# A change to a kernel

A Trainium2 kernel in Tile. Each change is traced through the code before it is run; then its result is given, and at the end why.

## The inputs

From the reference program:

~~~python
D_MODEL = 2048
BATCH = 1
SEQ = 256
DEPTH = 1
N_META = 16
N_HEADS = 8
N_KV_HEADS = 2
HEAD_DIM = 128
ATTN_WIDTH = N_HEADS * HEAD_DIM
KV_WIDTH = N_KV_HEADS * HEAD_DIM
N_IDX_HEADS = 16
IDX_DIM = 64
TOPK_MAX = 256
CONV_WIDTH = D_MODEL // 2
CONV_K = 3
D_FF = 5632
ROPE_THETA = 500000.0
ROT_DIV = 4
Q_BLOCK = 128
EPS = 1e-6
kernel_name = "hybrid_dsa_shortconv_macaron_block"
SPLITS = [ATTN_WIDTH, KV_WIDTH, KV_WIDTH, N_IDX_HEADS * IDX_DIM, IDX_DIM, N_IDX_HEADS,
          CONV_WIDTH, CONV_WIDTH, CONV_WIDTH, D_MODEL, D_MODEL]
IN_COLS = int(sum(SPLITS))
SPLIT_POINTS = [int(v) for v in np.cumsum(SPLITS)[:-1]]
_drawn_inputs = setup_inputs
def setup_inputs(seed: int = 0) -> dict:
    key = jax.random.key(seed)
    ks = jax.random.split(key, 20)
    f32 = jnp.float32
    def w(k, shape, fan_in):
        return jax.random.normal(k, shape, f32) * (fan_in ** -0.5)
    def gain(k, shape):
        return 1.0 + 0.02 * jax.random.normal(k, shape, f32)
    L = DEPTH
    return {
        "x": jax.random.normal(ks[0], (BATCH, SEQ, D_MODEL), f32),
        "meta_tokens": jax.random.normal(ks[1], (N_META, D_MODEL), f32),
        "ffn1_norm_g": gain(ks[2], (L, D_MODEL)),
        "ffn1_w_gate": w(ks[3], (L, D_MODEL, D_FF), D_MODEL),
        "ffn1_w_up": w(ks[4], (L, D_MODEL, D_FF), D_MODEL),
        "ffn1_w_down": w(ks[5], (L, D_FF, D_MODEL), D_FF),
        "mix_norm_g": gain(ks[6], (L, D_MODEL)),
        "w_in": w(ks[7], (L, D_MODEL, IN_COLS), D_MODEL),
        "q_norm_g": gain(ks[8], (L, HEAD_DIM)),
        "k_norm_g": gain(ks[9], (L, HEAD_DIM)),
        "conv_w": w(ks[10], (L, CONV_K, CONV_WIDTH), CONV_K),
        "conv_b": 0.01 * jax.random.normal(ks[11], (L, CONV_WIDTH), f32),
        "w_attn_branch": w(ks[12], (L, ATTN_WIDTH, D_MODEL), ATTN_WIDTH),
        "w_conv_branch": w(ks[13], (L, CONV_WIDTH, D_MODEL), CONV_WIDTH),
        "w_out": w(ks[14], (L, D_MODEL, D_MODEL), D_MODEL),
        "ffn2_norm_g": gain(ks[15], (L, D_MODEL)),
        "ffn2_w_gate": w(ks[16], (L, D_MODEL, D_FF), D_MODEL),
        "ffn2_w_up": w(ks[17], (L, D_MODEL, D_FF), D_MODEL),
        "ffn2_w_down": w(ks[18], (L, D_FF, D_MODEL), D_FF),
    }
def setup_inputs(seed=0):
    import zlib
    import numpy as np
    out = dict(_drawn_inputs(seed))
    spreads = {}
    factors = {'ffn1_norm_g': 4.243,
     'q_norm_g': 84.061,
     'k_norm_g': 27.85,
     'conv_b': 48.138,
     'ffn2_norm_g': 7.819}
    for name, (base, spread) in spreads.items():
        noise = np.random.default_rng([zlib.crc32(name.encode()), seed]).standard_normal(out[name].shape)
        drawn = base * np.exp(spread * noise) if base else spread * noise
        out[name] = __import__('jax').numpy.asarray(drawn.astype(out[name].dtype))
    for name, factor in factors.items():
        out[name] = (out[name] * factor).astype(out[name].dtype)
    return out
~~~

## The kernel

This version passes the check below. Parts that the changes do not touch are left out, as marked.

~~~python
from contextlib import ExitStack
import numpy as np
import concourse.bass as bass
import concourse.tile as tile
from concourse import mybir
from concourse._compat import with_exitstack
F32 = mybir.dt.float32
F32R = mybir.dt.float32r
AF = mybir.ActivationFunctionType
ALU = mybir.AluOpType
AX = mybir.AxisListType
P = 128
D = 2048
KD = D // P
# ... lines 15 to 17 left out
GROUPS = 6, 5
SEQ = 256
META = 16
T = META + SEQ
H = 8
# ... lines 23 to 26 left out
CW = 1024
KC = CW // P
# ... lines 29 to 39 left out
SIDE = [None, slice(0, META + P), slice(META + P, META + P + T)]
BOTH = META + P + T
NKW = DI + HI
SMALL = 3 * KD + 3 * KC + KC + 2 * HD
ROPE = 2 * 16 + 2 * 8
MM_BUFS = 4
RAW_BUFS = 3
SPLIT_BUFS = 4
AHEAD = 3
MORE = 0
MORE_RAW = 1
WARM = 4, 4, 1
LINE = 64
PITCH = 5 * LINE
LATER = LINE - META
SUB = 1024
HALF = 512
# ... lines 57 to 67 stand in the diff
RAW = 2048
LAG = dict(
    spread=(0, 0, 1, 1), gather=(0, 0, 0), silu=(1, 1), times=(1,), turn=(1, 1), move=4, hi=(28, 33),
    lo=(28, 33), last_times=(1,), last_turn=(5, 5, 8, 10), last_split=12, half=(3, 3), drain=(2, 4, 3),
    act_combos=(4, 12, 19, 32), factors=(7, 10, 12), out=(1, 1, 5, 17), act_split=(9, 14, 25, 33),
    below=(12, 17, 22, 30, 34), below_split=(15, 20, 30, 34, 35), fifth=(22, 25), late_below=(0, 5),
    late_split=(0, 6),
)
def order(n, mixed):
    out, i = [], 0
    while i < n:
        if i not in mixed:
            out += [(i, "0"), (i, "1")]
        else:
            out += [(i, x) for x in "ABCD"]
        i += 1
    return out
def down_mixed(g, d):
    return sorted((*DOWN_MIXED[GROUPS[g]], *(LAST_MORE if g and d else ())))
class Stream:
    def __init__(self, nc, raw_pool, split_pool):
        self.nc, self.raw_pool, self.split_pool = nc, raw_pool, split_pool
        self.loads, self.subs = [], []
        self.raw, self.ready = {}, {}
        self.n_loaded = self.n_split = self.at = 0
        self.blocks, self.waiting, self.steps = [], [], []
        self.first = []
        self.kept, self.done = 0, set()
        self.more, self.turn, self.ahead = [], 0, AHEAD
        self.more_raw, self.n_raw = [], 0
    def add(self, src, n, width, cuts=()):
        per = min(SUB // width, SUB // P)
        g = len(self.loads)
        self.loads.append((src, n * width, cuts))
        at = [0, *cuts, n] if cuts else [*range(0, n, per), n]
        for a, b in zip(at, at[1:]):
            view = lambda a=a, b=b: self.raw[g][:, a * width : b * width]
            self.subs.append((view, b - a, width, (g,) if b == n else ()))
    def add_part(self, name, src, made=None):
        def load(x):
            self.loads.append((x, x.shape[1], ()))
            return len(self.loads) - 1
        if name in "0A":
            self.own = load(src if name == "0" else src[:, HALF:]), name == "A" and load(made)
        g = self.own[name in "CD"]
        a, b = {"0": (0, 2), "1": (2, 4), "A": (0, 2), "B": (2, 3), "C": (0, 2), "D": (2, 4)}[name]
        self.subs.append((lambda: self.raw[g][:, a * HALF : b * HALF], b - a, HALF, (g,) if name in "1BD" else ()))
    def load_one(self, between=(), queues=()):
        src, n, cuts = self.loads[self.n_loaded]
        self.n_raw = (self.n_raw + 1) % (RAW_BUFS + len(self.more_raw))
        raw = self.more_raw[0] if self.more_raw and not self.n_raw else self.raw_pool.tile([P, RAW], F32, name="raw")
        at = [0, *(c * P for c in cuts), n]
        for a, b in zip(at, at[1:]):
            (queues.pop(0) if queues else self.nc.sync).dma_start(raw[:, a:b], src[:, a:b])
            if between:
                between.pop(0)()
        self.raw[self.n_loaded] = raw
# ... lines 125 to 132 left out
    def split(self, upto):
        nc = self.nc
        while self.n_split < min(upto, len(self.subs)):
# ... lines 136 to 139 left out
            hi, lo = self.place()
# ... lines 141 to 150 left out
    def place(self):
        if self.more:
            self.turn = (self.turn + 1) % (SPLIT_BUFS + len(self.more))
            if self.turn < len(self.more):
                return self.more[self.turn]
        return [self.split_pool.tile([P, SUB], F32R, name=n) for n in ("whi", "wlo")]
    def put(self, fn, slot):
        (self.waiting if slot % 2 else self.first).append((self.at + slot // 2, fn))
    def later(self, fn, lag=1, least=0):
        self.waiting.append((max(self.at + lag - 1, least), fn))
    def early(self, fn, lag=1, least=0):
        self.first.append((max(self.at + lag - 1, least), fn))
# ... lines 163 to 208 left out
):
    nc = tc.nc
    const = ctx.enter_context(tc.tile_pool(name="const", bufs=1))
    raw_pool = ctx.enter_context(tc.tile_pool(name="rawp", bufs=RAW_BUFS))
    split_pool = ctx.enter_context(tc.tile_pool(name="splitp", bufs=SPLIT_BUFS))
    tmp = ctx.enter_context(tc.tile_pool(name="tmp", bufs=2))
    psum = ctx.enter_context(tc.tile_pool(name="psum", bufs=MM_BUFS, space=bass.MemoryType.PSUM))
    ctx.enter_context(tc.manual_schedule())
    st = Stream(nc, raw_pool, split_pool)
    def chunks(src, i0, i1, width=P):
        for i in range(i0, i1):
            st.add(src[i], RAW // width, width)
    st.add(wgu1[0], RAW // P, P, (4, 8, 12))
    st.add(wgu1[1], RAW // P, P, (4, 8))
# ... lines 223 to 230 left out
    chunks(wcv, 0, 3 * KC)
# ... lines 232 to 235 left out
    made = []
    scratch = ctx.enter_context(tc.tile_pool(name="scratch", bufs=1, space=bass.MemoryType.DRAM))
    for g, n in enumerate(GROUPS):
        for f in range(n):
            now = sorted((*MIXED, *(FIFTH,) * ((g, f) in FIVE))) if gu else FIRST_MIXED
            sums = {i: scratch.tile([P, RAW], F32, name=f"made{gu + i}") for i in now}
            made += [(wgu2[gu + i], x) for i, x in sums.items()]
# ... lines 243 to 245 left out
        for d in (0, 2):
            now = down_mixed(g, d)
            sums = {i: scratch.tile([P, RAW], F32, name=f"sums{down + i}") for i in now}
            made += [(wd2[down + i], x) for i, x in sums.items()]
# ... lines 250 to 269 left out
    tmp.tile([P, 48], F32, name="fill", bufs=1)
# ... lines 271 to 288 left out
    st.later(tables, 16)
    o = 3 * KD
    gains = [first[:, :KD]] + [small[:, i * KD : (i + 1) * KD] for i in (1, 2)]
    cw = small[:, o : o + 3 * KC].rearrange("p (c k) -> p c k", k=3)
    cb = small[:, o + 3 * KC : o + 4 * KC]
    gq = small[:, o + 4 * KC : o + 4 * KC + HD]
    gk = small[:, o + 4 * KC + HD : o + 4 * KC + 2 * HD]
    def mm_tile(name="mm"):
        return psum.tile([P, 512], F32, name=name, tag="mm")
    def aux_tile(name="aux"):
        return psum.tile([P, 2, 512], F32, name=name, tag="aux", bufs=2)
# ... lines 300 to 313 left out
    def pair(ps, whi, wlo, x, first, last):
        nc.tensor.matmul(ps.rearrange("p (a t) -> p a t", a=2), whi, x, start=first, stop=False)
        nc.tensor.matmul(ps[:, :SEQ], wlo, x[:, 0, :], start=False, stop=last)
# ... lines 317 to 320 left out
    def tokens(ps_of, x, n):
        k = 0
        while k < n:
            blocks = [st.next()] + st.rest()
            for j, ps in ps_of.items():
                for i, (whi, wlo) in enumerate(blocks):
# ... lines 327 to 335 left out
    def quads(c, m, x, mixed, n, after_mixed, tail=False):
# ... lines 337 to 339 left out
        for i, name in order(n, mixed):
# ... lines 341 to 347 left out
            else:
# ... lines 349 to 352 left out
                unit = [(*p, b) for b, p in enumerate(unit[name])]
            plan.append((unit, i == max(mixed) and name == "D"))
        flat = [id(p[0]) for unit, _ in plan for p in unit]
        at = 0
# ... lines 357 to 368 left out
    def joined(out, ps):
        u = tmp.tile([P, T], F32, name="u", tag="sq")[:, :SEQ]
        nc.scalar.activation(u, ps[:, SEQ:], AF.Copy)
        nc.vector.tensor_add(out, ps[:, :SEQ], u)
    def add_to(x, ps, scale, pairs):
        n = x.shape[1]
        nc.vector.scalar_tensor_tensor(x, ps[:, :n], scale, x, op0=ALU.mult, op1=ALU.add)
        if pairs:
            u = tmp.tile([P, T], F32, name="u", tag="sq")[:, :SEQ]
            nc.scalar.activation(u, ps[:, SEQ:], AF.Copy, scale=scale)
            nc.vector.tensor_add(x, x, u)
    def split_into(hi, lo, src):
        nc.scalar.activation(hi, src, AF.Copy)
        nc.vector.tensor_sub(lo, src, hi.bitcast(F32))
    def parts(at):
        return (lambda k, c0=0, c1=T: act[:, k, 0, at + c0 : at + c1]), (
            lambda k, c0=0, c1=T: act[:, k, 1, at + c0 : at + c1]
        )
    def next_act(d, gain, c0, at, by_vector=False):
# ... lines 388 to 395 left out
    def square(d, c0):
        x = h[:, d, c0:]
        to = ssq[d % 2][:, c0:]
        sq = to if d < 2 else tmp.tile([P, T], F32, name="sq")[:, c0:]
        nc.scalar.activation(sq, x, AF.Square)
        if d > 1:
            nc.vector.tensor_add(to, to, sq)
    def rsqrt(dst, src, shape, scale, view=lambda x: x):
        n, m = shape
        v, y, z = (view(tmp.tile([P, T], F32, name=f"rs_{i}", bufs=1)[:n, :m]) for i in "vyz")
        def root():
            nc.vector.tensor_scalar(v, src, scale, EPS, op0=ALU.mult, op1=ALU.add)
# ... lines 408 to 415 left out
    def turned(dst, src, rows, cols):
        nc.vector.transpose(dst[rows * 32 : rows * 32 + 32], src[cols * 32 : cols * 32 + 32])
    def norm(row, lag, cols=False):
        box = {}
# ... lines 420 to 428 left out
            box[0][1]()
            if cols:
                nc.vector.tensor_mul(R2, R, R)
                turned(rcol[:, 0], R[:, :32], 0, 0)
                for q in range(4):
                    turned(
                        rcol[:, 1:3], R[:, META:].rearrange("p (j r b) -> p r j b", r=4, b=32)[:, q], q, q
                    )
        st.later(total, lag)
        st.early(across, lag + 1)
        st.later(lambda: box[0][0](), lag + 1)
        st.later(inverse, lag + 2)
    def start_tiles(two, n, xhi, xlo):
        four = [two[i // 2][:, i % 2, :] for i in range(4)]
        for k in range(KD):
            for ps in four:
# ... lines 445 to 454 stand in the diff
        def sums(n):
            b12, b11, b22, b21 = (box["x"][:, i * HALF : (i + 1) * HALF] for i in range(4))
            to, a, b, op = (
                (b22, b22, b12, "sub"), (b12, b12, b11, "sub"), (b11, b22, b11, "add"), (b21, b21, b11, "sub")
            )[n]
            getattr(nc.vector, f"tensor_{op}")(to, a, b)
        st.later(load, 1, at)
        for n in range(4):
            st.later(lambda n=n: sums(n), 1, at + every + n)
        st.later(lambda: nc.gpsimd.dma_start(to, box["x"]), 1, at + every + 4)
    def ffn_features():
        n = T
        xhi, xlo = parts(LATER)
        with tc.tile_pool(name="ffn1", bufs=2, reuse_waits="tile") as fp:
            mid = fp.tile([P, FHALF, 2, PITCH], F32R, name="mid", bufs=1)
            i_hi, i_lo = (mid[:, :, i, PITCH - n :] for i in range(2))
            def gate(pg, box):
                box["t"] = fp.tile([P, n], F32, name="t")
                nc.vector.tensor_mul(box["t"], pg[:, :n], R)
            def silu(box):
                box["s"] = fp.tile([P, n], F32, name="s")
                nc.scalar.activation(box["s"], box["t"], AF.Silu)
            def times(pu, box):
                box["v"] = fp.tile([P, n], F32, name="v")
# ... lines 479 to 485 stand in the diff
            for c in range(2):
                for f in range(FHALF):
                    box = {}
                    side = int(c == 0 and f < 2)
                    if side:
                        if f == 0:
                            four = start_tiles(two, n, xhi, xlo)
                        pg, pu = four[2 * f : 2 * f + 2]
                    else:
                        pg, pu = mm_tile("pg"), mm_tile("pu")
                        fmajor(pg[:, :n], xhi, xlo, KD)
                    st.later(lambda pg=pg, box=box: gate(pg, box), 1, least)
                    st.later(lambda box=box: silu(box), 2, least + 1)
                    if not side:
                        fmajor(pu[:, :n], xhi, xlo, KD)
                    st.later(lambda pu=pu, box=box: times(pu, box), 1 + side, least + 1)
                    st.later(lambda f=f, box=box: split_into(i_hi[:, f, :], i_lo[:, f, :], box["v"]), 2 + side, least + 1)
                for d in range(KD):
                    pd = mm_tile("pd")
                    fmajor(pd[:, :n], lambda k: i_hi[:, k, :], lambda k: i_lo[:, k, :], FHALF)
                    st.later(lambda d=d, pd=pd: add_to(h[:, d], pd, 0.5, False))
                    if c == 1:
                        st.later(lambda d=d: (next_act(d, gains[1], 0, LATER), square(d, 0)), 2)
# ... lines 509 to 520 left out
    def move_blocks(x):
        hold = scratch.tile([P, 4, 2, P], F32, name="hold", bufs=2)
# ... lines 523 to 528 left out
    def ffn_tokens():
        with ExitStack() as pools:
            fp = pools.enter_context(tc.tile_pool(name="ffn2", bufs=1, reuse_waits="tile"))
            mid = fp.tile([P, 4 * GROUPS[0], 2, SEQ], F32R, name="mid")
            u = fp.tile([P, 4, 512], F32, name="u")
            order_of = [*FIRST_MIXED, *(i for i in MIXED if i not in FIRST_MIXED)]
            comb = fp.tile([P, 3, 3, 2, P], F32R, name="comb")
            kept = {i: [comb[:, n, q] for q in range(3)] for n, i in enumerate(order_of[:3])}
# ... lines 537 to 545 left out
            st.more = [[fp.tile([P, SUB], F32R, name=f"{n}{i}") for n in ("whi", "wlo")] for i in range(MORE)]
            st.ahead = AHEAD + MORE
            st.more_raw = [fp.tile([P, RAW], F32, name="raws") for _ in range(MORE_RAW)]
            below = fp.tile([P, min(len(DOWN_MIXED[6]), 3), 3, 2, P], F32R, name="below")
# ... lines 550 to 558 left out
            def put(fns, slots):
                for fn, slot in zip(fns, slots, strict=True):
                    st.put(fn, slot)
# ... lines 562 to 580 left out
            def act_combos(i):
                if i in order_of[:3]:
                    rest = [comb[:, order_of.index(i)]]
                else:
                    kept[i] = [
                        tmp.tile([P, T], F32R, name=f"rs_{n}", bufs=1)[:, : 2 * P].rearrange("p (i t) -> p i t", i=2)
# ... lines 587 to 591 left out
            extra = fp.tile([P, T], F32R, name="extra")
            def homes(g, n):
                if g or n < 3:
                    return [halves[:, 3 * n : 3 * n + 3, :, 0] if g else below[:, n]]
                if not spare:
                    three = [tmp.tile([P, T], F32R, name=x, tag="sq") for x in ("sum2", "sum3")] + [extra]
                    spare.extend(x[:, None, : 2 * P].rearrange("p q (i t) -> p q i t", i=2) for x in three)
# ... lines 599 to 608 left out
            late["x"] = lambda: fp.tile([P, 4, 2, P], F32, name="mt")
# ... lines 610 to 616 left out
            put((add_up, root, lambda: (inverse(), nc.scalar.activation(rcol[:, 1, :2], rcol[:, 0, :2], AF.Copy, scale=0.5), written.add("rcol"))), LAG["factors"])
# ... lines 618 to 645 left out
            def turn_gated(box):
                s = gate_of()
                def one(j):
                    if j == 0:
                        box["x"] = fp.tile([P, 4, 2, P], F32, name="mt")
                    turn_block(box["x"], s, j)
                return [lambda j=j: one(j) for j in range(2)]
            def split_blocks(to, box):
                out = []
                for j in range(2):
                    x = lambda j=j: box["x"][:, :, j].rearrange("p r (f b) -> p f r b", f=4)
                    hi, lo = (to[:, :, i, j * P : (j + 1) * P].rearrange("p f (r b) -> p f r b", r=4) for i in range(2))
# ... lines 658 to 662 left out
            def split_last(to, m, f, g):
                split_into(to[:, :, 0], to[:, :, 1], m)
                written.update({("mid", g, f, 0), ("mid", g, f, 1)})
            turns = [0]
            def banks():
                sides = []
                for _ in range(2):
                    one, two = mm_tile("one"), mm_tile("two")
                    sides.append((aux_tile("three"), one, two))
# ... lines 672 to 679 left out
            def half_to(to, x, j):
                scale = known("rcol", rcol[:, 1, j - 1 : j])
                nc.vector.scalar_tensor_tensor(to, x, scale, to, op0=ALU.mult, op1=ALU.add)
            def halves_to(to, x):
                for j in (1, 2):
                    half_to(to[:, j - 1], x[:, j - 1], j)
# ... lines 686 to 694 left out
            def fifth(q, part):
                return known("fifth", below[:, 0, q - 1, part] if q else below[:, 1, 0, part])
            def put_last(i, slots, base):
                fns = act_combos(i)
                for fn, at in zip(fns, 5 * (slots[0],) + 8 * (slots[1],), strict=True):
                    (st.waiting if at % 2 else st.first).append((base + at // 2, fn))
            for g, n in enumerate(GROUPS):
                for f in range(n):
                    box = {}
                    x, c, m = banks()
                    if f == g == 0:
                        for i, *slots in zip(order_of, LAG["act_combos"], LAG["act_split"]):
                            if i in order_of[3:]:
                                st.put(lambda i=i, slots=slots, base=st.at: put_last(i, slots, base), LAG["factors"][-1] + 1)
                            else:
                                put(act_combos(i), 5 * (slots[0],) + 4 * (slots[1],))
                    now = {i: mixed[i] for i in (MIXED if f or g else FIRST_MIXED)}
                    if (g, f) in FIVE:
                        now[FIFTH] = fifth
                    if (g, f) == (g, 1 - g) and any(at[0] == g for at in FIVE):
                        written.discard("fifth")
                        fns = combos(halves, FIFTH, [below[:, 1, :1], below[:, 0]], "fifth")
                        put(fns, 5 * (LAG["fifth"][0],) + 4 * (LAG["fifth"][1],))
                    quads(c, m, lambda k, j, part: known(("act", k // 4), act_tokens(k, j, part)), now, 8, lambda m=m: put(spread(m), LAG["spread"]))
                    put(gather(x, c), LAG["gather"])
                    put(silu(), LAG["silu"])
                    to = mid[:, 4 * f : 4 * f + 4]
                    if f < n - 1:
                        put(times(), LAG["times"])
                        put(turn_gated(box), LAG["turn"])
                        st.put(lambda box=box: move_blocks(box["x"]), LAG["move"])
                        his, los = split_blocks(to, box)
                        for j in range(2):
                            st.put(his[j], LAG["hi"][j])
                            st.put(lambda lo=los[j], f=f, g=g, j=j: (lo(), written.add(("mid", g, f, j))), LAG["lo"][j])
                    else:
                        put(times(), LAG["last_times"])
                        def turn(r, box=box):
                            if r == 0:
                                box["m"] = fp.tile([P, 4, SEQ], F32, name="mt")
                            turn_columns(box["m"], gate_of(), r)
                        put([lambda r=r: turn(r) for r in range(4)], LAG["last_turn"])
                        st.put(lambda to=to, box=box, f=f, g=g: split_last(to, box["m"], f, g), LAG["last_split"])
                def middle_tokens(k, j, part, g=g):
                    return known(("mid", g, k // 4, j - 1), mid[:, k, part, (j - 1) * P : j * P])
                for q, (i, *slots) in enumerate(zip(DOWN_MIXED[n], LAG["below"], LAG["below_split"])):
                    fns = down_combos(g, q, i)
                    first = fns[0]
                    fns[0] = lambda first=first, i=i, g=g: ([known(("mid", g, i // 2, j), 0) for j in range(2)], first())
                    put(fns, 5 * (slots[0],) + (len(fns) - 5) * (slots[1],))
                for d in (0, 2):
                    x, c, m = banks()
                    every = (*DOWN_MIXED[n], *LAST_MORE)
                    now = {i: down_sum(g, every.index(i), i) for i in down_mixed(g, d)}
                    if g and d:
                        for i, *slots in zip(LAST_MORE, LAG["late_below"], LAG["late_split"]):
                            put(down_combos(g, every.index(i), i), 5 * (slots[0],) + 4 * (slots[1],))
                    def after(m=m, d=d):
                        put(spread(m), LAG["spread"])
                        put([lambda q=q: halves_to(ht[d + q], ends if q else u[:, 1:3]) for q in range(2)], LAG["half"])
                    quads(c, m, middle_tokens, now, 2 * n, after, g and d)
                    put(gather_down(d, x, c, g == 1), LAG["drain"] if not g else 4 * (0,))
            st.flush()
    ks = [(k,) for k in range(6)] + [(k, k + 1) for k in range(6, KD, 2)]
    def features(u):
        for d in ks[u]:
            next_act(d, gains[0], 0, LATER, d == 0)
    for u in range(len(ks)):
        if u <= AHEAD:
            features(u)
            st.split(u + 1)
        else:
            st.early(lambda u=u: features(u), u - AHEAD + 1)
    for d in range(KD):
        st.later(lambda d=d: square(d, 0), 5 + d * 7 // KD)
    ffn_features()
    late = {}
    with ExitStack() as mix:
        a_hi, a_lo = parts(LATER)
        mp = mix.enter_context(tc.tile_pool(name="mix", bufs=1, reuse_waits="tile"))
        small_pool = mix.enter_context(ExitStack())
        mw = small_pool.enter_context(tc.tile_pool(name="mixw", bufs=2, reuse_waits="tile"))
        zz = [mp.tile([P, 1024], F32, name=f"zz{j}", tag=f"zz{j}") for j in range(2)]
# ... lines 778 to 784 stand in the diff
        keys = mp.tile([P, 3 * (META + T) + BOTH], F32, name="keys", tag="keys")
        kall = keys[:, : 3 * (META + T)].rearrange("p (g t) -> p g t", g=3)
        acc = keys[:, 3 * (META + T) :]
        zk = [mp.tile([P, G * HD + (NKW if j else HD)], F32, name=f"zk{j}") for j in range(3)]
        steps = st.steps
        def squares(ss, z, nh):
            for i in range(nh):
                junk = mw.tile([P, HD], F32, name="junk", bufs=1)[: z.shape[0]]
                nc.scalar.activation(junk, z[:, i, :], AF.Square, accum_out=ss[:, i : i + 1])
        def scaled(z, rr, nh, gain):
            for i in range(nh):
                nc.scalar.activation(z[:, i, :], z[:, i, :], AF.Copy, scale=rr[:, i : i + 1])
            nc.vector.tensor_mul(z, z, gain[:, None, :].to_broadcast([z.shape[0], nh, HD]))
        def rotation(z, j, rows, nh, half, at):
            cs = rope[:rows, j, at : at + half][:, None, :].to_broadcast([rows, nh, half])
            sn = rope[:rows, j, at + half : at + 2 * half][:, None, :].to_broadcast([rows, nh, half])
            x1, x2 = z[:, :, :half], z[:, :, half : 2 * half]
            t = mw.tile([P, 4, P], F32, name="rot", tag="rot", bufs=1)
            w = [t[:rows, i, : nh * half].rearrange("p (h d) -> p h d", d=half) for i in range(4)]
            def products():
                nc.vector.tensor_mul(w[0], x1, cs)
                nc.vector.tensor_mul(w[1], x2, sn)
                nc.vector.tensor_mul(w[2], x2, cs)
# ... lines 808 to 823 left out
        def visit(*fns):
            return lambda: [fn() for fn in fns]
        def keep(i, ps, rows):
            if i % 3 == 0:
                zf[i // 3] = soft_tile("zf").rearrange("p a t -> p (a t)")[:, : 3 * T].rearrange("p (i t) -> p i t", i=3)
            to = zf[i // 3][:rows, i % 3, :]
            if i < 3:
                nc.scalar.activation(to, ps[:rows, :T], AF.Copy)
            else:
                nc.vector.tensor_mul(to, ps[:, :T], R)
        for i, rows in enumerate((HD, HD, NKW, HD, HD)):
            ps = mm_tile("pkv")
            fmajor(ps[:rows, :T], a_hi, a_lo, KD)
            st.later(lambda i=i, ps=ps, rows=rows: keep(i, ps, rows))
        def kv_turn(j):
            px = aux_tile("pkv")
            for i, rows in enumerate((HD, HD, NKW, HD, HD)):
# ... lines 841 to 845 left out
            st.later(
# ... lines 847 to 851 left out
        def few_turn():
            for q in range(4):
                n = 3 if q < DI // 32 else 2
                to = zk[0].rearrange("p (i c b) -> p c i b", c=4, b=32)[:, q, :n]
                turned(to, zf[0][:, :n, :32], 0, q)
                to = vt[2].rearrange("p (i c b) -> p c i b", c=4, b=32)[:, q]
                turned(to, zf[1][:, :G, T - 32 :], 0, q)
# ... lines 859 to 861 left out
        ki2 = mw.tile([P, 3, 2, DI], F32, name="ki2", tag="cx", bufs=1)
        rows_of = [32, P, P]
        hss = mp.tile([P, 16], F32, name="hss")
        hrr = mp.tile([P, 16], F32, name="hrr")
        def heads(j, n, nh):
            return (zz[j - 1] if nh == H else zk[j])[:n, : nh * HD].rearrange("p (h d) -> p h d", d=HD)
# ... lines 868 to 872 left out
        def h_norm(m):
            root, inverse = rsqrt(hrr[:, :m], hss[:, :m], (P, m), 1.0 / HD)
            root()
            st.later(inverse)
# ... lines 877 to 886 left out
        def k_turn(j):
# ... lines 888 to 897 left out
            st.later(after)
# ... lines 899 to 903 left out
        steps += [nothing, visit(lambda: kv_turn(1), lambda: kv_turn(2)), few_turn]
        steps += [k_squares, lambda: h_norm(3 * G), nothing]
        steps += [lambda j=j: k_prep(j) for j in (0, 1, 2)] + [k_few]
        steps += [visit(lambda: k_turn(1), lambda: k_turn(2))]
        for i in range(2):
            pi = {j: mm_tile(f"pi{j}") for j in (1, 2)}
            tokens(pi, act_tokens, KD)
            for j in (1, 2):
                st.later(lambda i=i, j=j, ps=pi[j]: take(zz[j - 1][:, i * 512 : (i + 1) * 512], ps, j))
        def turn(dst, j):
            px = aux_tile("pqt")
            for c in range(8):
                nc.tensor.transpose(
                    px[:, c // 4, c % 4 * P : (c % 4 + 1) * P], zz[j - 1][:, c * P : (c + 1) * P], ident
                )
            st.later(
                lambda: nc.scalar.activation(
                    dst[:, :, (j - 1) * P : j * P], px.rearrange("p a (c t) -> p (a c) t", t=P), AF.Copy
                )
            )
# ... lines 924 to 926 left out
        def qi_steps():
            steps.extend([qi_prep, nothing, visit(*[lambda j=j: turn(qiT, j) for j in (1, 2)]), nothing])
            for g in (0, 2, 4, 6):
                steps.extend([visit(*[lambda g=g, i=i: index(g + i, 1 + i) for i in range(2)]), nothing])
            steps.extend(lambda i=i: top(1, i) for i in range(8))
        st.later(qi_steps)
        def pair_of(px):
            return px[:, :, :BOTH]
        def index(p, lag):
# ... lines 936 to 945 left out
            def after():
                r = soft_tile("relu")
                nc.scalar.activation(r, pair_of(px), AF.Relu)
                for a in range(2):
                    hh = 2 * p + a
                    for j in (1, 2):
                        x = acc[:, SIDE[j]]
                        nc.vector.scalar_tensor_tensor(
                            x, r[:, a, SIDE[j]], zk[j][:, 2 * HD + DI + hh : 2 * HD + DI + hh + 1],
                            cbias[:, SIDE[j]] if hh == 0 else x, op0=ALU.mult, op1=ALU.add,
                        )
            st.later(after, lag)
# ... lines 958 to 960 left out
            nc.vector.max(out=m8, in_=a)
            nc.vector.match_replace(out=a, in_to_replace=m8, in_values=a, imm_value=GONE)
        def mask():
            a = soft_tile("mask")[:, 0]
            nc.vector.tensor_scalar(a, acc, GONE_CUT, NEG, op0=ALU.is_gt, op1=ALU.mult)
            c = SIDE[2].start
            for to, at, n in ((0, 0, c), (c, c + SEQ, META), (c + META, c, SEQ)):
                nc.vector.tensor_tensor(
                    acc[:, to : to + n], a[:, at : at + n], cbias[:, at : at + n], op=ALU.min
                )
        pw, pT = {}, {}
        def scores(p, lag):
            px = aux_tile("psc")
            for a in range(2):
                hh = 2 * p + a
                for j in (1, 2):
                    at = META * (2 - j)
                    nc.tensor.matmul(
                        px[:, a, SIDE[j]],
                        qT[:, hh, (j - 1) * P : j * P],
                        kall[:, hh // (H // G), at : at + SEEN[j]],
                        start=True,
                        stop=True,
                    )
            def after():
                s = pw[p] = soft_tile("soft")
                nc.vector.scalar_tensor_tensor(
                    s, pair_of(px), SCALE, acc[:, None, :].to_broadcast([P, 2, BOTH]), op0=ALU.mult, op1=ALU.add
                )
                mx = mw.tile([P, 2, 2], F32, name="mx")
                sm = mw.tile([P, 2, 2], F32, name="sm")
                for j in (1, 2):
                    nc.vector.tensor_reduce(mx[:, j - 1], s[:, :, SIDE[j]], axis=AX.X, op=ALU.max, negate=True)
                def power():
                    for a in range(2):
                        for j in (1, 2):
                            x = s[:, a, SIDE[j]]
                            nc.scalar.activation(
                                x, x, AF.Exp, bias=mx[:, j - 1, a : a + 1], accum_out=sm[:, j - 1, a : a + 1]
# ... lines 1000 to 1005 left out
                st.later(power)
                st.early(share, 3)
            st.later(after, lag)
        def p_turn(p):
# ... lines 1010 to 1012 left out
            for a in range(2):
                for i, at in enumerate((0, c, c + P)):
                    nc.tensor.transpose(px[:, a, i * P : (i + 1) * P], s[:, a, at : at + P], ident)
                nc.tensor.transpose(px[: 2 * META, a, 3 * P :], s[:, a, c - 2 * META : c], ident)
            def after():
                tx = mp.tile([P, 2, 2, SEQ], F32, name=f"pTx{p}", tag=f"zz{p % 2}")
                tm = mw.tile([P, 2, META], F32, name="pTm")
                nc.gpsimd.memset(tx[:, :, 1, TAIL:P], 0.0)
                nc.gpsimd.memset(tm, 0.0)
                nc.scalar.activation(tx[:, :, 0, :], px[:, :, :SEQ], AF.Copy)
                nc.scalar.activation(tx[:, :, 1, P:], px[:, :, SEQ : SEQ + P], AF.Copy)
                nc.scalar.activation(tx[:META, :, 1, TAIL:P], px[:META, :, 3 * P + TAIL :], AF.Copy)
                nc.scalar.activation(tm[: 2 * META], px[: 2 * META, :, 3 * P + TAIL :], AF.Copy)
                pT[p] = tx, tm
            st.later(after)
        def values(p0):
            px = aux_tile("ppv")
            for i in range(2):
                p = p0 + i
                tx, tm = pT.pop(p)
                g = 2 * p // (H // G)
                cols = slice(g * HD, (g + 1) * HD)
                ph = px[:, i].rearrange("p (a t) -> p a t", a=2)
                nc.tensor.matmul(ph, vt[0][:, cols], tx[:, :, 0, :], start=True, stop=False)
                nc.tensor.matmul(ph[:, :, TAIL:], vt[1][:, cols], tx[:, :, 1, TAIL:], start=False, stop=False)
                nc.tensor.matmul(ph[:, :, P + TAIL :], vt[2][:, cols], tm, start=False, stop=True)
                to = ys[:, 2 * p : 2 * p + 2]
                st.later(lambda to=to, ph=ph: split_into(to[:, :, 0, :], to[:, :, 1, :], ph), 1 + i)
        def q_steps():
            left = len(steps)
            prep = []
            for j in (1, 2):
                z = heads(j, P, H)
                prep += [
                    lambda z=z, j=j: scaled(z, hrr[:, H * (j - 1) : H * j], H, gq),
                    *rotation(z, j, P, H, HD // 8, 0),
                ]
            new = [lambda j=j: squares(hss[:, H * (j - 1) : H * j], heads(j, P, H), H) for j in (1, 2)]
            new += [lambda: h_norm(2 * H)] + [nothing] * max(left - 3, 1)
            tops = [lambda i=i: top(2, i) for i in range(8)]
            new += [prep[0], tops[0], prep[1], tops[1], visit(prep[2], tops[2])]
            new += [prep[3], tops[3], prep[4], tops[4], visit(prep[5], tops[5]), tops[6]]
            new += [visit(*[lambda j=j: turn(qT, j) for j in (1, 2)]), tops[7], mask]
            for i in range(left):
                new[i] = visit(steps[i], new[i])
            for p in (0, 2):
                new += [
                    visit(lambda p=p: scores(p, 1), lambda p=p: scores(p + 1, 2)), nothing, nothing, nothing, nothing,
                    visit(lambda p=p: p_turn(p), lambda p=p: p_turn(p + 1)), nothing,
                    lambda p=p: values(p), nothing,
                ]
            steps[:] = new
        for i in range(2):
            pq = {j: mm_tile(f"pq{j}") for j in (1, 2)}
            tokens(pq, act_tokens, KD)
            for j in (1, 2):
                st.later(lambda i=i, j=j, ps=pq[j]: take(zz[j - 1][:, i * 512 : (i + 1) * 512], ps, j))
        st.later(q_steps)
        CV0 = META - 2
        NV = SEQ + 2
        wide = (lambda k: a_hi(k, CV0)), (lambda k: a_lo(k, CV0))
        def narrow(k):
            return act[:, k, :, LATER + META : LATER + T]
        def conv_x(px):
            t = mw.tile([P, 2, NV], F32, name="cx", bufs=1)
            nc.vector.tensor_mul(t[:, 0, :], px[:, :NV], R2[:, CV0:])
            return t
        def conv_c(pcg, t):
            nc.vector.tensor_mul(t[:, 1, :], pcg[:, :NV], t[:, 0, :])
        def conv_first(c, t):
            y = mw.tile([P, SEQ], F32, name="cy")
            nc.scalar.activation(
                y, t[:, 1, :SEQ], AF.Identity, scale=cw[:, c, 0:1], bias=cb[:, c : c + 1]
            )
            return y
        def conv_rest(c, t, y):
            for i in (1, 2):
                nc.vector.scalar_tensor_tensor(
                    y, t[:, 1, i : i + SEQ], cw[:, c, i : i + 1], y, op0=ALU.mult, op1=ALU.add
                )
            nc.gpsimd.tensor_mul(y, y, R[:, META:])
        def conv_b(c, pb, y):
            t = mw.tile([P, SEQ], F32, name="t", tag="cy")
            joined(t, pb)
# ... lines 1097 to 1103 stand in the diff
            st.later(lambda px=px, box=box: box.update(x=conv_x(px)))
            fmajor(pcg[:, :NV], *wide, KD)
            st.later(lambda pcg=pcg, box=box: conv_c(pcg, box["x"]))
            st.later(lambda c=c, box=box: box.update(y=conv_first(c, box["x"])), 2)
            st.later(lambda c=c, box=box: conv_rest(c, box["x"], box["y"]), 2)
            paired(pb, narrow, KD)
            st.later(lambda c=c, pb=pb, box=box: conv_b(c, pb, box["y"]))
        while steps:
            steps.pop(0)()
            st.flush()
        jobs = []
        def jobs_pool():
# ... lines 1116 to 1123 stand in the diff
            sg = mp.tile([P, 2, 512], F32, name="sg", tag="vts")
            for j in (1, 2):
                nc.scalar.activation(sg[:, j - 1], pgt[j], AF.Sigmoid, scale=rcol[:, j, :1])
            return sg
        def conv_merge(g, pbr, sg):
            for j in (1, 2):
                nc.vector.tensor_mul(m[g // 2][:, g % 2, j - 1], pbr[j], sg[:, j - 1])
        places = [("c0",), ("c1",), ("zz0", "zz1"), ("tA",)]
        def attn_merge(g, pbr, sg):
            for j in (1, 2):
                nc.vector.tensor_mul(sg[:, j - 1], pbr[j], sg[:, j - 1])
            nc.vector.tensor_add(sg, sg, m[g // 2][:, g % 2])
            mt = mp.tile([P, 4, SEQ], F32, name="mt", tag="keys")
            per = 2 if g == 3 else 1
            for r in range(4):
                st.later(lambda r=r: turn_columns(mt, sg, r), 2 + r // per)
            st.later(lambda: to_ms(g, mt), 2 + 4 // per)
        def to_ms(g, mt):
            tags = places[g]
            n = 4 // len(tags)
            for i, tag in enumerate(tags):
                t = mp.tile([P, n, 2, SEQ], F32R, name=f"ms{4 * g + n * i}", tag=tag)
                split_into(t[:, :, 0], t[:, :, 1], mt[:, n * i : n * (i + 1)])
                ms.update({4 * g + n * i + k: t[:, k] for k in range(n)})
        def conv_out(k, j, part):
            return cs[k // 4][:, k % 4, part, (j - 1) * P : j * P]
        def attn_out(k, j, part):
            return ys[:, k, part, (j - 1) * P : j * P]
        spare = mp.tile([P, 2, 512], F32, name="spare", tag="zz0")
        def turn_h(g, r, q):
            src = h[:, 4 * g : 4 * g + 4, META:].rearrange("p f (j r b) -> p r j f b", j=2, r=4)[:, r]
            dst = (ht[g] if g else spare).rearrange("p j (f q b) -> p q j f b", f=4, q=4)[:, q]
            turned(dst, src, r, q)
        for g in range(4):
            for r in range(4):
                for q in (0, 2):
                    steps.append(lambda g=g, r=r, q=q: (turn_h(g, r, q), turn_h(g, r, q + 1)))
        steps.append(lambda: nc.scalar.activation(ht[0], spare, AF.Copy))
        for branch, merge in ((conv_out, conv_merge), (attn_out, attn_merge)):
            for g in range(4):
# ... lines 1164 to 1166 left out
                st.later(lambda pgt=pgt, box=box: box.update(s=gate(pgt)))
                pbr = {j: mm_tile(f"pbr{j}") for j in (1, 2)}
                tokens(pbr, branch, KC)
                st.later(lambda g=g, pbr=pbr, box=box, merge=merge: merge(g, pbr, box["s"]))
# ... lines 1171 to 1176 left out
        late["junk"] = lambda: mp.tile([P, 512], F32, name="junk", tag="vts")
        late["x"] = lambda: mp.tile([P, 4, 2, P], F32, name="mx", tag="keys")
# ... lines 1179 to 1184 left out
        def to_act(g, x):
            late["done"](g)
            for f in range(4):
                d = 4 * g + f
                hi, lo = (
                    act[:, d, i, LATER + META :][:, :SEQ].rearrange("p (j r b) -> p j r b", j=2, r=4) for i in range(2)
# ... lines 1191 to 1197 left out
        for g in range(4):
# ... lines 1199 to 1201 left out
            st.put(lambda g=g, po=po, box=box: add_out(g, po, box), LAG["out"][0])
            st.put(lambda g=g, box=box: turn_out(g, box), LAG["out"][1])
            st.put(lambda box=box: move_blocks(box["x"]), LAG["out"][2])
            st.put(lambda g=g, box=box: to_act(g, box["x"]), LAG["out"][3])
# ... lines 1206 to 1213 left out
def _chunks(tiles):
    flat = np.ascontiguousarray(tiles.transpose(1, 0, 2)).reshape(P, -1, RAW)
# ... lines 1216 to 1223 left out
def _quads(a, b):
    k = a.shape[1] // 512
    a, b = (x.reshape(P, k // 2, 2, 512).transpose(1, 0, 2, 3) for x in (a, b))
    return np.stack([b[:, :, 0], a[:, :, 0], b[:, :, 1], a[:, :, 1]], 2).reshape(-1, P, RAW)
def _down_quads(w):
    cut = GROUPS[0] * 512
# ... lines 1230 to 1235 left out
def _rope():
# ... lines 1237 to 1244 left out
    for j, (t0, n) in enumerate(TT):
# ... lines 1246 to 1248 left out
def _cbias():
    t = META + np.arange(SEQ).reshape(2, P).T[:, :, None]
    b = np.where(np.arange(T)[None, None, :] <= t, np.float32(0), np.float32(NEG)).astype(np.float32)
    return np.concatenate([b[:, 0, : SEEN[1]], b[:, 1]], 1)
def _layout(x, meta_tokens, ffn1_norm_g, ffn1_w_gate, ffn1_w_up, ffn1_w_down, mix_norm_g, w_in, q_norm_g,
            k_norm_g, conv_w, conv_b, w_attn_branch, w_conv_branch, w_out, ffn2_norm_g, ffn2_w_gate,
            ffn2_w_up, ffn2_w_down):
    hh = np.concatenate([meta_tokens, x[0]], 0)
    hh = hh.T.reshape(KD, P, T).transpose(1, 0, 2).reshape(P, -1)
    a = {"h": np.concatenate([_columns(ffn1_norm_g[0]), hh], 1)}
    a["small"] = np.ascontiguousarray(
        np.concatenate(
            [
# ... lines 1262 to 1264 left out
                conv_w[0].reshape(3, KC, P).transpose(2, 1, 0).reshape(P, 3 * KC),
# ... lines 1266 to 1276 left out
    widths = [H * HD, G * HD, G * HD, HI * DI, DI, HI, CW, CW, CW, D, D]
    at = np.concatenate([[0], np.cumsum(widths)])
# ... lines 1279 to 1282 left out
    a["wcv"] = np.stack([_tiles(xc, P), _tiles(gc_, P), _tiles(gb, P)], 1).reshape(3 * KC, P, KD * P)
# ... lines 1284 to 1289 left out
def kernel(**inputs):
# ... lines 1291 to 1295 left out
    for name in _INS:
        x = np.ascontiguousarray(laid[name])
        arrays[f"in_{name}_dram"] = x
        args.append(nc.dram_tensor(f"in_{name}_dram", x.shape, mybir.dt.from_np(x.dtype), kind="ExternalInput").ap())
    args.append(nc.dram_tensor("out_0_dram", (SEQ // P, P, D), F32, kind="ExternalOutput").ap())
# ... lines 1301 to 1304 left out
    return got.reshape(1, SEQ, D)
~~~

## The check

Each version is built for the chip and then run in the instruction-level simulator with its race detector on. The run must end, and the outputs must be finite and agree with the reference within bounds. A version can fail by a data race, a semaphore race, a deadlock, NaN or inf, wrong values, a read of memory that it has not written, or a refusal by the build. The simulator fills memory that was never written with NaN and refuses most reads of bytes that still belong to an earlier tile. Tile gives a tile its slot at its first write; tiles of one tag take their slots in the order in which the code first writes them, while other ready work may be reordered; a deadlock over slots is found when the kernel is built. The race detector takes semaphore waits and drains, with what follows from them, as order. Queue order serves between TensorE's matmuls and transposes, except in the row-tile case below; on another engine it does not order a compute instruction's write after an earlier compute instruction's read, whatever the distance. It also counts as data races, when nothing orders them, two engines on one PSUM bank and 32-partition quadrant, reads included; two matmuls from different row tiles of one tiling mode into one bank and quadrant; and two Pool instructions in which different Q7 cores both read or both write the same 16 partitions, the cores being counted from each operand's start partition. A wait on an engine's compute instruction covers its earlier compute instructions. Most reads of SBUF or PSUM bytes last written under another tensor's name are refused, padding included.

## Change 1, to the kernel above

~~~diff
--- before.py
+++ after.py
@@ -57,11 +57,14 @@
 MIXED = 1, 3, 5, 6
 FIRST_MIXED = 5,
 FIFTH = 4
-FIVE = ()
+FIVE = (*((0, f) for f in range(1, GROUPS[0])), *((1, f) for f in range(GROUPS[1])))
 LAST_MORE = 3, 4
 JOBS_FROM = 24
 JOBS_EVERY = 5
 JOBS = 46
+MID_JOBS = 10
+MID_FROM = 3
+MID_EVERY = 5
 LATE_FROM = 4
 LATE_EVERY = 6
 DOWN_MIXED = {6: (6, 8, 9, 10), 5: (5, 6, 7)}
@@ -445,10 +448,10 @@
                 whi, wlo = st.next()
                 mac(ps[:, :n], whi, wlo, xhi(k), xlo(k), k == 0, k == KD - 1)
         return four
-    def job(pool, bufs, src, to, at, every, touch):
+    def job(place, src, to, at, every, touch):
         box = {}
         def load():
-            box["x"] = pool[0].tile([P, RAW], F32, name="made", bufs=bufs)
+            box["x"] = place()
             if touch:
                 nc.vector.tensor_copy(box["x"][:, :1], ones[:, :1])
             nc.gpsimd.dma_start(box["x"], src)
@@ -479,7 +482,10 @@
                 nc.vector.tensor_mul(box["v"], pu[:, :n], R)
                 nc.vector.tensor_mul(box["v"], box["v"], box["s"])
             for i, (src, to) in enumerate(made[:JOBS]):
-                job([fp], 3, src, to, st.at + JOBS_FROM + i * JOBS_EVERY - 1, JOBS_EVERY, i < 3)
+                job(
+                    lambda: fp.tile([P, RAW], F32, name="made", bufs=3), src, to,
+                    st.at + JOBS_FROM + i * JOBS_EVERY - 1, JOBS_EVERY, i < 3,
+                )
             two = [aux_tile(f"start{i}") for i in range(2)]
             norm(two[0][:, :, T : T + T // 2], 13)
             least = st.at + 14
@@ -778,7 +784,11 @@
         qiT = mp.tile([P, 8, SEQ], F32, name="qiT", tag="tA")
         qT = mp.tile([P, H, SEQ], F32, name="qT", tag="tB")
         ys = mp.tile([P, H, 2, SEQ], F32R, name="ys")
-        cs = [mp.tile([P, KC // 2, 2, SEQ], F32R, name=f"cs{i}", tag=f"c{i}") for i in range(2)]
+        for i, (src, to) in enumerate(made[JOBS : JOBS + MID_JOBS]):
+            job(
+                lambda i=i: mp.tile([P, RAW], F32, name="made", tag=f"c{i % 2}"), src, to,
+                st.at + MID_FROM + i * MID_EVERY, MID_EVERY, i < 2,
+            )
         vts = mp.tile([P, 4, G * HD], F32, name="vts", tag="vts")
         vt = [vts[:, j] for j in range(3)]
         nc.gpsimd.memset(vt[2], 0.0)
@@ -1097,7 +1107,10 @@
             nc.vector.tensor_mul(y, t, y)
             to = cs[c // 4][:, c % 4]
             split_into(to[:, 0, :], to[:, 1, :], y)
+        cs = []
         for c in range(KC):
+            if not c:
+                st.later(lambda: cs.extend(mp.tile([P, KC // 2, 2, SEQ], F32R, name=f"cs{i}", tag=f"c{i}") for i in range(2)))
             box = {}
             px, pcg, pb = mm_tile("pxc"), mm_tile("pcg"), mm_tile("pb")
             fmajor(px[:, :NV], *wide, KD)
@@ -1116,8 +1129,11 @@
             small_pool.close()
             jobs.append(mix.enter_context(tc.tile_pool(name="jobs", bufs=2, reuse_waits="tile")))
         st.later(jobs_pool, 3)
-        for i, (src, to) in enumerate(made[JOBS:]):
-            job(jobs, 2, src, to, st.at + LATE_FROM + i * LATE_EVERY, LATE_EVERY, i < 2)
+        for i, (src, to) in enumerate(made[JOBS + MID_JOBS :]):
+            job(
+                lambda: jobs[0].tile([P, RAW], F32, name="made", bufs=2), src, to,
+                st.at + LATE_FROM + i * LATE_EVERY, LATE_EVERY, i < 2,
+            )
         m = [mp.tile([P, 2, 2, 512], F32, name=f"m{i}", tag=t) for i, t in enumerate(("tA", "tB"))]
         ms = {}
         def gate(pgt):
~~~

### Trace

1. The diff, hunk by hunk.
- Constants: `FIVE` goes from empty to (0,1)..(0,5) and (1,0)..(1,4), ten pairs. `MID_JOBS = 10`, `MID_FROM = 3`, `MID_EVERY = 5` are new.
- `job`: takes a `place` callable instead of pool and bufs. It touches the box tile `made`, [P, 2048] F32, 8192 bytes per partition.
- `ffn_features`: same tile, tag and bufs 3, now through a lambda.
- Mix pool: the early `cs` list goes. Ten jobs take `made` tiles under tags `c0` and `c1` alternately.
- Conv loop: `cs` becomes an empty list, filled by an `st.later` callback at c = 0, with the same tags `c0` and `c1`.
- Late jobs: start at `made[JOBS + MID_JOBS :]`, pool `jobs[0]`, bufs 2.

2. The length of `made`. Gate entries before the change: 1 for the first f, then 10 * 4, giving 41. Down entries: group 0 has 4 + 4, group 1 has 3 + 5, giving 16. The old total is 57, so 11 late jobs. `FIVE` adds one per pair, so 67 now: 46 + 10 + 11. The late part still has 11 jobs, the last starting at 4 + 60 and storing at 4 + 60 + 10 = 74 blocks. The branches give 8 gates of 8 plus 8 products of 4, or 96. The late count fits.

3. Do the lambdas bind correctly? The FFN1 lambda reads only `fp`, and the late one reads `jobs[0]` when called, after `jobs_pool` has appended. The mid lambda binds `i=i`. `job` binds src and to as arguments and has its own box. This closes.

4. Sizes and legality. A `c0` slot was KC//2 * 2 * 256 = 2048 elements of 4 bytes, which is 8192 bytes. `made` in the mix pool is also 8192 bytes, so nothing grows. The `touch` copy is an ordinary VectorE write of column 0, later overwritten by the Pool DMA; Tile tracks both. The sums are F32 on VectorE. Legal.

5. The unit of `st.at`. The body of `next` is left out. With one step per sub, FFN1 has 2 * (22 * 2 * 2) = 176 gate and up subs, plus 2 * 352 / 8 = 88 down subs, 264 in all. The passing constants end at 24 - 1 + 45 * 5 + 9 = 257, just inside the pool's life. Steps also fit: the lists of `steps` are sized in the same unit. One sub per step agrees with the printed constants.

6. Reuse between mid jobs. Job i loads at S + 3 + 5i, sums at S + 8 + 5i to S + 11 + 5i, and stores at S + 12 + 5i. Job i + 2, same tag, loads at S + 13 + 5i.
- Job 0 (`c0`): load S+3, store S+12. Job 2 loads at S+13, after that.
- Job 4 (`c0`): load S+23, store S+32. Job 6 loads at S+33.
- Job 8 (`c0`): load S+43, sums S+48, 49, 50, 51, store S+52.
- Job 9 (`c1`): load S+48, sums S+53 to 56, store S+57.
Among the jobs every store is traced before the next first write of its tag, so the slot wait points backwards. This closes.

7. Where does the conv loop begin in the same count? Between the job loop and the conv loop stand:
- five `fmajor(..., KD)` for keys and values: 16 blocks of width 128 (80 for NKW), `per` = 8, so 2 subs each, 10 in all;
- two `tokens(pi, act_tokens, KD)`: width 512, `per` = min(2, 8) = 2, so 8 subs each, 16;
- two `tokens(pq, ...)`: 16.
The sum is 42. Some stream additions are left out, but the shapes of the consumed blocks are printed. At c = 0, `st.at` is S + 42, and the callback that extends `cs` becomes due at S + 42. It makes no write, and Tile gives the slot only at the first write.

8. When is `cs0` first written? In `conv_b(0)`: `to = cs[c // 4][:, c % 4]`, then `split_into(to[:, 0, :], to[:, 1, :], y)`. It is posted after px (S+43, 44), pcg (S+45, 46) and pb (S+47, 48), by `st.later(...)` with lag 1, so due at S + 48 and run at the following boundary. `cs1` is first written at c = 4, about S + 72, after job 9's store at S + 57. The `c1` side is in order.

9. Is job 8 finished with `c0` at S + 48? No. From step 6, its `made` tile was first written at S + 43, and at S + 48 only its first sum is due. Sums 1 to 3 and the store `nc.gpsimd.dma_start(to, box["x"])` come at S + 49 to S + 52, later in the code. Could `cs0` take the slot before job 8? The order within a tag is that of first writes, and job 8's load is at S + 43, before S + 48. So `cs0` needs job 8's release.

10. Following that need through. `split_into` puts an ACT copy into `hi`, then `nc.vector.tensor_sub(lo, src, hi.bitcast(F32))`. The ACT copy waits for the release of job 8's tile. The release needs sums 1 to 3 on VectorE and the Pool store. `tc.manual_schedule()` keeps the traced order, in which the VectorE subtraction stands before those sums and waits for the ACT copy. The Trainium skill "PSUM — Partial Sum Buffer" states that VectorE's and ScalarE's queues are strict FIFO, so the sums cannot pass it. The circle is ACT copy, release of `made`, VectorE sums, VectorE subtraction, ACT copy.

11. Could the count be short enough to escape? By step 10's circle, `conv_b(0)` would need to come behind job 8's last sum, at S + 51, about three more subs ahead of it. The printed loops give none.

12. The fifth combination. `fifth` reads `below[:, 0, q - 1]` and `below[:, 1, 0]`, written by `combos` posted at (0,1) and (1,0), slots 22 and 25, that is 11 and 12 subs ahead. In `order`, i = 0 and 2 take two subs, and i = 1 and 3 take four, so i = 4 begins after 12. `known` checks that the name is written; its body is left out. Down combos into `below` for g = 0 are posted after the group's last f, whose gate reads are already traced; g = 1 uses `halves` for its down homes. No clear fault shows.

13. DRAM order of the sums: jobs consume `made` in list order. The mid jobs store well before the second FFN reads. Nothing is left unmade.

14. Weighing. The late count, sizes, lambda binding and `c1` side hold. The riskiest new access is the first write of `cs0` at about S + 48, inside the S + 43 to S + 52 life of job 8's `made` tile on the same single slot. It does not depend on timing, only on traced order, and is met when the kernel is built. What remains uncertain is the hidden step accounting in `next` and the left-out lines. The forecast is a slot deadlock.

Verdict before the run: it deadlocks (chance of passing: 27 in 100).

### Result

The version deadlocked.

~~~text
DeadlockException: Deadlock detected!
Tile raw_10440 (needed by I-10441, InstDMACopy from kernel.py::124) is waiting for a slot of tag 'raw' (without tag= or offset=, a tile's tag is its name) of pool 'rawp' (bufs=3); all of that tag's slots are held by raw_10221, raw_10299, raw_10364.
Tile cs0_10122 (needed by I-10374, InstActivation from kernel.py::384) is waiting for a slot of tag 'c0' of pool 'mix' (bufs=1); all of that tag's slots are held by made_10172.
If the tiles on a line above must be live at the same time, raise bufs= for their tag or give some of them another tag.
  line 1317, in kernel: with tile.TileContext(nc) as tc:
~~~

## Trying a fix

Steps 8 to 10 found this fault: `cs0_10122`, wanted by the ACT copy I-10374, waits for tag `c0` of pool `mix`, held by `made_10172`, job 8's tile. The `raw` line likely follows. A repair must finish every `c0` job before about S + 48.

~~~diff
--- before.py
+++ after.py
@@ -63,5 +63,5 @@
 JOBS_EVERY = 5
 JOBS = 46
-MID_JOBS = 10
+MID_JOBS = 8
 MID_FROM = 3
 MID_EVERY = 5
~~~

Job 6 becomes the last on `c0`, storing at S + 42, and job 7 the last on `c1`, at S + 47; `cs0` follows at about S + 48, `cs1` at S + 72. All 67 sums stay: 46 + 8 + 13. The last late job loads at block 76 and stores at 86, inside the branches' 96. No tile grows. The risk is hidden step accounting or a value fault in the fifth combinations that the deadlock hid. Chance of passing: 83 in 100.

The patched version passed the check.

The pass confirms that taking jobs 8 and 9 out of the mid phase removes the deadlock; nothing ran on a chip. The patch cures the fault, giving up two mid-phase jobs, which run late. That `made_10172` is job 8's tile is inferred from the count. "A repair must finish every `c0` job before about S + 48" is too strong: tracing the first write of `cs0` after job 8's store, or giving `cs0` a tag of its own, would also remove this wait; neither was tested. The try's counts rest partly on left-out lines: S + 48 on the body of `next`, and the branches' 96 on the gate's stream calls in lines 1164 to 1166.

## Why change 1 failed

The deciding rule comes from the code and the message: an earlier tile of a one-slot tag must have all its accesses ordered before the first write of the tag's next tile. Before the change, `cs0` was the first tile of tag `c0`, and no `made` tile took that tag, so its first write had nothing to wait for there.

On a chip. The build stops while the instructions are being ordered, so no program exists and nothing reaches a chip.

The trace in hindsight. The forecast was right, with the right cause. Steps 6 to 9 decided it. The message bears out the order, since a `cs0` tile waits for a `made` tile, and the patched version passes without the last job on each tag. Step 5 is false in "2 * (22 * 2 * 2) = 176" and "264 in all": the cuts `(4, 8, 12)` and `(4, 8)` give 4 and 3 subs instead of 2 and 2, so at least 179 and 267. The finding does not rest on it. Step 5's unit of one step per sub was inferred, as the body of `next` is left out. Step 12 rested on the unseen bodies of `known` and `combos`; the deadlocked build could not test it, and the patched version, which keeps `FIVE`, passed.

To carry over. When a tile borrows a one-slot tag, compare its last access, here job 8's store, and not only its first write, with the first write of the tile that takes the tag next. Moving the `tile()` call later does not help if that write stays where it was.
